# A change to a kernel

A Trainium2 kernel in Tile. Each change is traced through the code before it is run; then its result is given, and at the end why.

## The inputs

From the reference program:

~~~python
D_MODEL = 1024
BATCH = 1
SEQ = 256
DEPTH = 2
A_HEADS = 8
A_HEAD_DIM = 64
A_WIDTH = A_HEADS * A_HEAD_DIM
DILATED_PATTERNS = ((128, 1), (512, 4), (2048, 16))
A_HALF_STEPS = 64
A_BLOCK = 64
REL_BUCKETS = 32
REL_MAX_DISTANCE = 1024
B_HEADS = 4
B_KEY_DIM = 128
B_VAL_DIM = 256
B_K_WIDTH = B_HEADS * B_KEY_DIM
B_V_WIDTH = B_HEADS * B_VAL_DIM
B_GATE_RANK = 16
B_GATE_NORMALIZER = 16.0
C_HEADS = 12
C_HEAD_DIM = 128
C_WIDTH = C_HEADS * C_HEAD_DIM
MIX_WIDTH = A_WIDTH + B_V_WIDTH
AB_IN_WIDTH = 3 * A_WIDTH + 2 * B_K_WIDTH + B_V_WIDTH + 2 * B_GATE_RANK + MIX_WIDTH
C_IN_WIDTH = 5 * C_WIDTH
CHUNK = 32
N_EVEN = (DEPTH + 1) // 2
N_ODD = DEPTH // 2
NORM_EPS = 1e-5
DEEPNORM_ALPHA = (2 * DEPTH) ** 0.25
DEEPNORM_BETA = (8 * DEPTH) ** -0.25
DN_HEADS = 8
DN_DK = 64
DN_DV = 64
DN_CHUNK = 64
CONV_W = 4
DN_QKV = DN_HEADS * (2 * DN_DK + DN_DV)
NSA_HEADS = 8
NSA_GROUPS = 2
NSA_HPG = NSA_HEADS // NSA_GROUPS
NSA_DH = 64
CMP_LEN = 32
CMP_STRIDE = 16
SEL_LEN = 64
def setup_inputs(seed=0):
    out = dict(first_inputs(seed))
    for name, value in second_inputs(seed + 1).items():
        if name != "x":
            out[name + "_2"] = value
    return out
def setup_inputs(seed=0):
    import zlib
    import numpy as np
    out = dict(_drawn_inputs(seed))
    spreads = {}
    factors = {'gla_gate_up': 2.699,
     'gla_gate_bias': 4.956,
     'gla_norm': 7.85,
     'hgrn_lower_bounds': 8.0,
     'hgrn_norm': 8.0,
     'rel_bias': 8.0,
     'b_ada_2': 3.366,
     'norm_mix_2': 2.7,
     'dn_norm_2': 6.5,
     'cmp_pos_2': 7.676,
     'q_norm_2': 8.0,
     'k_norm_2': 8.0,
     'norm_ffn_2': 4.588}
    for name, (base, spread) in spreads.items():
        noise = np.random.default_rng([zlib.crc32(name.encode()), seed]).standard_normal(out[name].shape)
        drawn = base * np.exp(spread * noise) if base else spread * noise
        out[name] = jnp.asarray(drawn.astype(out[name].dtype))
    for name, factor in factors.items():
        out[name] = (out[name] * factor).astype(out[name].dtype)
    return out
~~~

## The kernel

This version passes the check below. Parts that the changes do not touch are left out, as marked.

~~~python
import math
from contextlib import ExitStack
import numpy as np
import concourse.bass as bass
import concourse.tile as tile
from concourse import mybir
from concourse._compat import with_exitstack
import concourse._compat as _compat
def _quiet(msg, *args, **kwargs):
    pass
_compat.warn_once_per_call_stack = _quiet
_compat.log.warn_once_per_call_stack = _quiet
# ... lines 13 to 15 left out
except Exception:
    pass
# ... lines 18 to 20 left out
I32 = mybir.dt.int32
U8 = mybir.dt.uint8
AF = mybir.ActivationFunctionType
OP = mybir.AluOpType
AX = mybir.AxisListType.X
# ... lines 26 to 63 left out
        off[k] = (cols, v.shape[1])
        cols += v.shape[1]
    arr = np.concatenate([np.asarray(v, np.float32) for v in c.values()], 1)
    rel = np.arange(512) - 255
    cnt = (np.abs(rel) <= 64).astype(int) + (rel % 4 == 0) + (rel % 16 == 0)
    t5 = np.zeros((40, 512), np.float32)
    t5[_t5_bucket(rel), np.arange(512)] = 1.0
    t5[32:] = np.where(cnt > 0, np.log(np.maximum(cnt, 1)), -BIG)[None]
    return np.ascontiguousarray(arr, np.float32), off, t5
class Net:
    def __init__(self, ctx, tc, a, out, dump=None):
        self.ctx, self.tc, self.nc, self.a, self.out = ctx, tc, tc.nc, a, out
        self.dumps = dump or {}
        nc = self.nc
        self.ring = {}
        E = ctx.enter_context
        self.cp = E(tc.tile_pool(name="cst", bufs=1))
        self.xp = E(tc.tile_pool(name="xres", bufs=1))
# ... lines 82 to 88 stand in the diff
        self.op = E(tc.tile_pool(name="operand", bufs=1))
        self.pl = E(tc.tile_pool(name="plin", bufs=3, space=PS))
        self.pm = E(tc.tile_pool(name="pmix", bufs=2, space=PS))
        self.pn = E(tc.tile_pool(name="pmix2", bufs=3, space=PS))
        arr, off, _ = _consts()
        self.ident = self.cp.tile([128, 128], F32, name="ident")
        nc.sync.dma_start(out=self.ident, in_=a["cst"][:, 0:128])
        pi = self.posi = self.cp.tile([128, 3], I32, name="posi")
        nc.gpsimd.memset(pi, 0)
        pos = a["positions_2"]
        nc.gpsimd.dma_start(out=pi[:, 0:2], in_=pos[0].rearrange("(t p) -> p t", p=128))
        nc.gpsimd.dma_start(out=pi[:15, 2:3], in_=pos[0, 31:256:16].rearrange("(c o) -> c o", o=1))
        ct = self.cp.tile([128, arr.shape[1] - 128], F32, name="cst")
        nc.gpsimd.dma_start(out=ct, in_=a["cst"][:, 128:])
        self.c = {k: ct[:, o - 128:o - 128 + n] for k, (o, n) in off.items() if k != "ident"}
        self.kv = (1e-5, 1e-6, 1.0, 0.0, 1.0 / D, 1.0 / 256, 1.0 / 128)
        kc = self.kc = self.cp.tile([128, 8], F32, name="kc")
        for i, v in enumerate(self.kv):
# ... lines 107 to 120 left out
    def warm(self, ps, cols, n=3, prev=None):
        for _ in range(n):
# ... lines 123 to 136 left out
    def ts(self, out, a, s1, s2, op0, op1=None):
        if op1 is None:
            return self.nc.vector.tensor_scalar(out, a, s1, None, op0=op0)
        return self.nc.vector.tensor_scalar(out, a, s1, s2, op0=op0, op1=op1)
# ... lines 141 to 148 left out
    def pbank(self):
        return self.pm.tile([128, 512], F32, name="pm")
    def nbank(self):
        return self.pn.tile([128, 512], F32, name="pn")
    def set_lnexp(self):
        i = self.nc.scalar.preload_act_table_set(LN_EXP)
        self.tc.keep_in_program_order(i)
    def rsqrt(self, out, in_, scale, eps, pool):
        t = pool.tile(list(in_.shape), F32, name="rsq")
        self.ts(in_, in_, scale, eps, OP.mult, OP.add)
        self.act(out, in_, AF.Ln)
        self.act(out, out, AF.Exp, scale=-0.5)
        self.tt(t, out, out, OP.mult)
        self.tt(t, t, in_, OP.mult)
        self.ts(t, t, -0.5, 1.5, OP.mult, OP.add)
        self.tt(out, out, t, OP.mult)
    def split(self, hi, lo, raw, behind=None, tt=None):
        i = self.act(hi, raw)
# ... lines 167 to 172 stand in the diff
            wr, tag = self.wpools[0][self.wcount % len(self.wpools[0])], "wr"
        self.wcount += 1
        raw = wr.tile([128, 2048], F32, name="wr", tag=tag)
        raw = raw[:, :nk * ncol].rearrange("p (k c) -> p k c", k=nk)
        self.wdma = self.nc.sync.dma_start(out=raw, in_=src)
        self.behind(self.wdma, self.wafter)
        return raw
    def wtile(self, w, k0, nk, c0, ncol, src=None):
        if src is None:
            src = w[k0 * 128:(k0 + nk) * 128, c0:c0 + ncol].rearrange("(k p) c -> p k c", p=128)
        raw = self.wload(src, nk, ncol)
        out = []
        step = max(1, 1024 // ncol)
        for k in range(0, nk, step):
            n = min(step, nk - k)
            wp = self.wpools[1][self.scount // 3 % len(self.wpools[1])]
            hi = wp.tile([128, 1024], F32R, name="wh")[:, :n * ncol].rearrange("p (k c) -> p k c", k=n)
            lo = wp.tile([128, 1024], F32R, name="wl")[:, :n * ncol].rearrange("p (k c) -> p k c", k=n)
            ia = self.act(hi, raw[:, k:k + n, :])
            self.scount += 1
            pool = self.moe_on and (self.wcount <= 1 or self.scount % 8 == 0)
            iv = (self.ptt if pool else self.tt)(lo, raw[:, k:k + n, :], hi.bitcast(F32), OP.subtract)
            if self.moe_on and 2 < self.wcount < 6:
# ... lines 196 to 198 left out
            for i in range(n):
                out.append((hi[:, i, :], lo[:, i, :]))
# ... lines 201 to 218 left out
    def lin_fm(self, X, w, c0, ncols, KT, epi):
        for j in range(0, ncols, 256):
            ps = self.pl.tile([128, 2, 256], F32, name="pl")
            for k0 in range(0, KT, 8):
                nk = min(8, KT - k0)
                W = self.wtile(w, k0, nk, c0 + j, 256)
                for k in range(nk):
                    for m in range(2):
                        c = slice(m * 128, m * 128 + 128)
                        self.mm3(ps[:, m, :], (W[k][0][:, c], W[k][1][:, c]), X(k0 + k),
                                 k0 + k == 0 and m == 0, k0 + k == KT - 1 and m == 1)
            epi(j // 128, ps)
    def lin_tm(self, X, w, c0, ncols, KT, epi, step=512):
        for j in range(0, ncols, step):
            nw = min(step, ncols - j)
            pss = [self.pl.tile([128, 512], F32, name="pl") for _ in range(2)]
            for k0 in range(0, KT, 4):
                nk = min(4, KT - k0)
                W = self.wtile(w, k0, nk, c0 + j, nw)
                for k in range(nk):
                    kt = k0 + k
                    xh, xl = X(kt)
# ... lines 241 to 245 left out
    def hilo(self):
        hi = self.op.tile([128, 8, 256], F32R, name="xTh")
        lo = self.op.tile([128, 8, 256], F32R, name="xTl")
        return hi, lo, lambda k: (hi[:, k, :], lo[:, k, :])
    def pair(self, pool, use, dtype=F32):
        if use in self.ring:
            self.ring[use].append(self.ring[use].pop(0))
            return self.ring[use][-1]
        tag, bufs = self.tags.get(use, (use, 2))
        return pool.tile([128, 2, 256], dtype, name=use, tag=tag, bufs=bufs)
    def feat_sum(self, pool, tag, on, out, first, last):
        st = [0, None]
        def add(v):
# ... lines 259 to 261 left out
            elif n < 3:
                t = self.pair(pool, tag) if n == 1 else acc
# ... lines 264 to 266 left out
            if n >= 2:
                for i in range(2):
                    self.sumd = self.mm(out, on, (acc if n == 2 else v)[:, i, :], first and n == 2 and i == 0,
                                        last and n == 3 and i == 1, skip_group_check=True)
        return add
    def load_x(self, pool):
# ... lines 273 to 277 left out
        hi, lo, X = self.hilo()
        self.xf = self.xp.tile([128, 8, 256], F32, name="xf")
        for f in range(0, 8, 2):
# ... lines 281 to 284 left out
            self.split(hi[:, f:f + 2, :], lo[:, f:f + 2, :], ps)
            self.ptt(self.xf[:, f:f + 2, :], hi[:, f:f + 2, :].bitcast(F32), lo[:, f:f + 2, :].bitcast(F32), OP.add)
        return X
    def layer_ab(self):
        nc, tc, a = self.nc, self.tc, self.a
        with ExitStack() as cx:
# ... lines 291 to 293 left out
            X = self.load_x(p1)
# ... lines 295 to 303 left out
            pt = self.pbank()
# ... lines 305 to 307 left out
            self.ts(tb, tb, 8.0, None, OP.mult)
            tbd = self.dp.tile([8, 512], F32, name="tbd")
            nc.gpsimd.dma_start(out=tbd, in_=tb)
            def lin_vb(c0, n):
                self.lin_tm(X, w, 2560 + c0, n, 8, lambda c, n, T, ps: self.act(vb[:, T, c0 + c:c0 + c + n], ps),
# ... lines 313 to 317 left out
            self.lin_fm(X, w, 1536, 512, 8, lambda m, ps: self.act(qb[:, m:m + 2, :], ps, scale=128 ** -0.5))
            self.lin_fm(X, w, 2048, 512, 8, lambda m, ps: self.act(kb[:, m:m + 2, :], ps))
            pt = self.pbank()
# ... lines 321 to 331 left out
            for hh in range(2):
                for d in range(2):
                    pz = self.pm.tile([128, 2, 256], F32, name="pm")
                    ab = p1.tile([128, 2, 256], F32, name="lga", bufs=2)
                    for i in range(2):
# ... lines 337 to 341 left out
                        self.ts(lg[:, d, h, :], pz[:, i, :], b, 0.0, OP.add, OP.min)
# ... lines 343 to 357 left out
            self.lin_fm(X, w, 3616, 512, 8, lambda m, ps: self.silu_ps(g[:, m:m + 2, :], ps))
# ... lines 359 to 361 left out
            self.lin_fm(X, w, 0, 512, 8, lambda m, ps: self.act(qa[:, m:m + 2, :], ps))
            self.lin_fm(X, w, 512, 512, 8, lambda m, ps: self.act(ka[:, m:m + 2, :], ps))
            self.lin_tm(X, w, 1024, 512, 8, lambda c, n, T, ps: self.act(va[:, T, :], ps))
# ... lines 365 to 371 left out
            for h in range(4):
                self.lin_fm(X, w, 4128 + 256 * h, 256, 8,
                            lambda m, ps: self.silu_ps(g[:, 4 + 2 * h:6 + 2 * h, :], ps))
                po = self.nbank().rearrange("p (a b) -> p a b", a=2)
# ... lines 376 to 383 left out
    def layer_c(self):
        nc, tc, a = self.nc, self.tc, self.a
        with ExitStack() as cx:
# ... lines 387 to 389 left out
            hi, lo, X = self.hilo()
            self.apply_ln(p2, 0, hi, lo)
# ... lines 392 to 409 left out
            self.ts(om, l1, -1.0, 1.0, OP.mult, OP.add)
# ... lines 411 to 413 left out
            for gr in range(3):
# ... lines 415 to 419 left out
                def epi_f(d):
                    def epi(m, ps):
                        self.sig(f[:, d, m:m + 2, :], ps)
                        for i in range(2):
                            h = gr * 4 + m + i
                            self.ts(f[:, d, m + i, :], f[:, d, m + i, :], om[:, h:h + 1], l1[:, h:h + 1],
# ... lines 426 to 434 left out
                self.lin_fm(X, w, 1536 + c0, 512, 8, epi_f(0))
                self.lin_fm(X, w, 3072 + c0, 512, 8, epi_f(1))
                self.lin_fm(X, w, c0, 512, 8, epi_silu(q, 128 ** -0.5))
                self.lin_tm(X, w, 4608 + c0, 512, 8, lambda c, n, T, ps: self.act(v[:, T, :], ps))
# ... lines 439 to 441 left out
                for hh in range(2):
                    sl = slice(2 * hh, 2 * hh + 2)
                    A = scan.group(q[:, sl, :], f[:, 0, sl, :], f[:, 1, sl, :], lf[:, 0, sl, :], lf[:, 1, sl, :], 1.0)
                    if hh == 0:
                        self.lin_fm(X, w, 6144 + c0, 512, 8, epi_silu(g, 1.0))
                    po = self.nbank().rearrange("p (a b) -> p a b", a=2)
# ... lines 448 to 455 left out
    def load_cols(self, pool, src, n, tag, rtag=None):
        t = pool.tile([n, 128], F32, name=tag + "r", tag=rtag or tag + "r")
        self.nc.gpsimd.dma_start(out=t, in_=src)
        ps = self.pbank()
# ... lines 460 to 463 left out
    def attn_a(self, p2, tbd, qa, ka, va, hp):
# ... lines 465 to 468 left out
        for i in range(2):
# ... lines 470 to 472 left out
            bts.append(bt)
            pss.append(self.pn.tile([128, 2, 256], F32, name="pn"))
# ... lines 475 to 480 left out
        for ps in pss:
# ... lines 482 to 484 left out
            nc.vector.tensor_reduce(out=mx, in_=ps, op=OP.max, axis=AX)
            self.ts(mx, mx, -0.125, None, OP.mult)
# ... lines 487 to 489 left out
            for T in range(2):
                self.ts(s[:, T, :], s[:, T, :], z[:, 2 + T:3 + T], None, OP.mult)
# ... lines 492 to 497 left out
            pTs.append(pT)
        po = self.nbank()
# ... lines 500 to 504 left out
    def head_norm(self, p2, po, nv, gain, gate, yh, yl, ones, joint, eps=None, raw=None):
# ... lines 506 to 524 left out
    def out_ln(self, pool, Y, w):
        alpha = float(np.float32(4.0 ** 0.25))
        pss = self.nbank().rearrange("p (a b) -> p a b", a=2)
        on = self.ones(1.0 / D)
        s1 = self.feat_sum(pool, "lns1", on, pss[:, 0, :], True, False)
        s2 = self.feat_sum(pool, "lns2", on, pss[:, 1, :], False, True)
        def epi(m, ps):
            z = self.xf[:, m:m + 2, :]
            self.stt(z, z, alpha, ps, OP.mult, OP.add)
            sq = self.pair(pool, "lnsq")
# ... lines 535 to 537 left out
        self.lin_fm(Y, w, 0, D, 12, epi)
# ... lines 539 to 542 left out
        self.ts(rs, rs, 0.0, None, OP.max)
# ... lines 544 to 546 left out
    def apply_ln(self, pool, layer, hi=None, lo=None, then=None):
        g, b = self.lnc[:, layer * 8:layer * 8 + 8], self.lnc[:, 16 + layer * 8:24 + layer * 8]
        bc = lambda t: t[:, None, :].to_broadcast([128, 2, 256])
        for f in range(0, 8, 2):
            x = self.xf[:, f:f + 2, :]
            t = self.pair(pool, "lnt")
            self.tt(t, x, bc(self.rs), OP.mult)
            self.tt(t, t, bc(self.mr), OP.subtract)
            for i in range(2):
                k = dict(scale=g[:, f + i:f + i + 1], bias=b[:, f + i:f + i + 1])
                if hi is not None:
                    self.act(hi[:, f + i, :], t[:, i, :], AF.Identity, **k)
                if i:
                    self.ts(x[:, i, :], t[:, i, :], k["scale"], k["bias"], OP.mult, OP.add)
                else:
                    self.act(x[:, i, :], t[:, i, :], AF.Identity, **k)
            if hi is not None:
                self.tt(lo[:, f:f + 2, :], x, hi[:, f:f + 2, :].bitcast(F32), OP.subtract)
            if then:
                then(f, x)
    def square_sum(self, pool, pss, direct=False):
        on = self.ones(1.0 / D)
        add = self.feat_sum(pool, "rms1", on, pss, True, True)
        n = [0]
        def f(x):
            sq = self.pair(pool, "lnsq")
# ... lines 573 to 583 left out
    def residual(self, pool, gate, direct=False):
        pss = self.nbank()[:, :256]
        add = self.square_sum(pool, pss, direct)
# ... lines 587 to 592 left out
    def apply_rms(self, pool, sc, sh, hi, lo):
        for f in range(0, 8, 2):
            u = self.pair(pool, "lnt")
            for i in range(2):
                k = f + i
                self.stt(u[:, i, :], self.xf[:, k, :], sc[:, k:k + 1], self.rs, OP.mult, OP.mult)
                self.act(hi[:, k, :], u[:, i, :], AF.Identity, bias=sh[:, k:k + 1])
                self.stt(lo[:, k, :], u[:, i, :], sh[:, k:k + 1], hi[:, k, :].bitcast(F32), OP.add, OP.subtract)
# ... lines 601 to 614 left out
    def ada_first(self):
        w, o0 = self.a["w_ada_2"][0], None
        for r in range(6):
            o = self.ada_bias(self.aw, 0, r)
            acc = self.aw.tile([128, 1024], F32, name="adacc", bufs=1)
            for k in range(8):
                for h in range(2):
# ... lines 622 to 624 left out
                    if k == 0:
                        i = self.ts(acc[:, c], raw, self.cs[:, 0:1], None, OP.mult)
# ... lines 627 to 643 left out
    def ada_dve(self, pool):
        w = self.a["w_ada_2"][1]
        for r in range(6):
            o = self.ada_bias(pool, 1, r)
            acc = pool.tile([128, 1024], F32, name="ada2", bufs=2)
            for k in range(8):
                raw = pool.tile([128, 1024], F32, name="adar", bufs=4)
                self.nc.sync.dma_start(out=raw, in_=w[k * 128:k * 128 + 128, r * 1024:(r + 1) * 1024])
                if k == 0:
                    i = self.ts(acc, raw, self.cs[:, 0:1], None, OP.mult)
# ... lines 654 to 656 left out
                if k == 7:
                    ps = self.nbank()[:, :256]
# ... lines 659 to 670 left out
    def prep_mod(self, l, r0, n, i):
# ... lines 672 to 674 left out
        ps = self.pbank()
# ... lines 676 to 688 left out
    def angles(self, pool):
# ... lines 690 to 695 left out
        for i in range(3):
            self.ts(ang[:, i, :], self.c["inv"], pf[:, i:i + 1], None, OP.mult)
# ... lines 698 to 704 left out
        for o, ph in ((self.cos, 0.25), (self.sin, 0.0)):
            self.ts(n, ang, 1.0 / tp, ph, OP.mult, OP.add)
            self.ts(n, n, MG, None, OP.add)
            self.ts(n, n, MG, None, OP.subtract)
# ... lines 709 to 711 left out
            self.ts(r, r, ph * tp, 3.14159, OP.add, OP.min)
            self.ts(r, r, -3.14159, None, OP.max)
# ... lines 714 to 723 left out
    def mixer(self, l):
        nc, tc, a = self.nc, self.tc, self.a
        with ExitStack() as cx:
# ... lines 727 to 734 left out
            hi, lo, X = self.hilo()
            if l == 0:
                pss = self.nbank()[:, :256]
                add = self.square_sum(p2, pss, True)
                self.apply_ln(p2, 1, then=lambda f, x: add(x))
                self.rms_stats(pss)
            self.apply_rms(p2, scm, mod[:, 0:8], hi, lo)
            w = a["w_in_2"][l]
            dq = p0.tile([128, 8, 256], F32, name="dq")
            dv = p1.tile([128, 4, 256], F32, name="dv")
            def conv(m0, ps):
                for i in range(2):
                    m = m0 + i
                    y = p2.tile([128, 256], F32, name="cvy")
                    self.act(y, ps[:, i, :], scale=cw[:, 36 + m:37 + m])
                    for j in range(3):
                        d = 3 - j
                        self.stt(y[:, d:], ps[:, i, :256 - d], cw[:, j * 12 + m:j * 12 + m + 1], y[:, d:],
                                 OP.mult, OP.add)
                    o = dq[:, m, :] if m < 8 else dv[:, m - 8, :]
                    self.sig(o, y)
                    self.tt(o, o, y, OP.mult)
# ... lines 757 to 767 stand in the diff
            mg = [p0.tile([128, 8, 256], F32, name="mg%d" % i, tag=("dq", "mg")[i]) for i in range(2)]
            def gate(i):
                self.lin_fm(X, w, 3368 + i * 1024, 1024, 8, lambda m, ps: self.sig(mg[i][:, m:m + 2, :], ps))
            def branch_b(m, ps):
                g = mg[1][:, m:m + 2, :]
                self.tt(g, g, ps, OP.mult)
            def branch_a(m, ps):
                g = mg[0][:, m:m + 2, :]
                self.tt(g, g, ps, OP.mult)
                (self.tt if m == 6 else self.ptt)(g, g, mg[1][:, m:m + 2, :], OP.add)
                self.split(yh[:, m:m + 2, :], yl[:, m:m + 2, :], g)
            gate(1)
            gate(0)
            self.lin_fm(ob, a["w_ob_2"][l], 0, 1024, 4, branch_b)
            oah = p0.tile([128, 4, 256], F32R, name="oah", tag="nqT")
            oal = p0.tile([128, 4, 256], F32R, name="oal", tag="nkT")
            self.split(oah, oal, oa)
            yh, yl, Y = self.hilo()
            self.lin_fm(lambda k: (oah[:, k, :], oal[:, k, :]), a["w_oa_2"][l], 0, 1024, 4, branch_a)
        return Y
    def delta(self, l, p1, p2, dq, dv, tm, z):
# ... lines 789 to 798 left out
        be = p1.tile([128, 2, 8], F32, name="dbe")
# ... lines 800 to 815 left out
        self.ts(b64, c["blk64"], 1.0 / 64, None, OP.mult)
# ... lines 817 to 825 left out
        for hp in range(4):
            dds = []
            for h in (2 * hp, 2 * hp + 1):
                gt = p2.tile([128, 2, 128], F32, name="dgt")
                for T in range(2):
                    self.ts(gt[:, T, :], c["gt"], g[:, T, h:h + 1], None, OP.mult)
# ... lines 832 to 839 left out
                dds.append(dd)
            rows = [slice(64 * i, 64 * i + 64) for i in range(2)]
            p0 = [self.pm.tile([128, 2, 256], F32, name="pm") for _ in range(2)]
# ... lines 843 to 848 left out
            p_1 = [self.pm.tile([128, 2, 128], F32, name="pm") for _ in range(2)]
# ... lines 850 to 855 left out
            for h in (2 * hp, 2 * hp + 1):
# ... lines 857 to 859 left out
                nc.vector.tensor_reduce(out=cb[:, :, h], in_=bd.rearrange("p t b j -> p t j b"), op=OP.add, axis=AX)
# ... lines 861 to 906 left out
    def solve(self, p1, p2, dv, z, A0, UA1, W32, dn, b64, inv32):
        nc = self.nc
        V = p1.tile([128, 2, 512], F32, name="dV")
        for T in range(2):
            ps = self.pbank()
# ... lines 912 to 915 left out
        X = p1.tile([128, 2, 512], F32, name="dX", tag="dv")
        Rt = p1.tile([128, 512], F32, name="dRt", tag="cbl")
        for n in range(8):
            T, cc = divmod(n, 4)
            r = slice(32 * cc, 32 * cc + 32)
            if T:
                pq = [self.pbank()[:, :256] for _ in range(2)]
            else:
                ps = self.pbank()
                pq = ps[:, :256], ps[:, 256:]
            for q in range(2):
                cq = slice(q * 256, q * 256 + 256)
                src = V[:, T, :]
                if cc:
                    for h in range(4 * q, 4 * q + 4):
                        xc = slice(h * 64, h * 64 + 64)
                        u = A0(h)[0:32 * cc, 1, r] if T == 0 else UA1[0:32 * cc, h, 1, r]
                        self.mm(pq[q][r, (h % 4) * 64:(h % 4) * 64 + 64], u, X[0:32 * cc, T, xc])
# ... lines 934 to 938 left out
                self.act(X[r, T, cq], pq[q][r, :])
            if n == 0:
                inv32(1)
            if n == 3:
                ps = self.pbank()
                for q in range(2):
                    cq = slice(q * 256, q * 256 + 256)
                    for h in range(4 * q, 4 * q + 4):
                        xc = slice(h * 64, h * 64 + 64)
                        self.mm(ps[:, xc], A0(h)[:, 1, 128:256], X[:, 0, xc])
                    self.tt(V[:, 1, cq], V[:, 1, cq], ps[:, cq], OP.subtract)
            if cc == 3:
                sl = slice(T * 128, T * 128 + 128)
                po, pr = (t().rearrange("p (a b) -> p a b", a=4) for t in ((self.nbank, self.nbank), (self.pbank, self.pbank))[T])
                for h in range(8):
                    xc = slice(h * 64, h * 64 + 64)
                    o = po[64 * (h % 2):64 * (h % 2) + 64, h // 2, :]
                    self.mm(o, X[:, 0, xc], A0(h)[:, 0, sl], True, T == 0)
                    if T:
                        self.mm(o, X[:, 1, xc], UA1[:, h, 0, :], False, True)
# ... lines 959 to 966 left out
    def compress(self, l, kv, p1, p2, tm, col, pos):
# ... lines 968 to 971 left out
        ps = self.pn.tile([128, 2, 256], F32, name="pn")
# ... lines 973 to 979 left out
        for g in range(2):
            nc.vector.tensor_tensor(
                out=bl[:, :, g, :],
                in0=bass.AP(tensor=xx.tensor, offset=xx.offset + g * 256, ap=[list(xx.ap[0]), [2, 16], [16, 15]]),
                in1=pos[:, :, None].to_broadcast([128, 16, 15]), op=OP.add)
        ph = self.nbank()
# ... lines 986 to 998 left out
    def rope(self, out, src, cos, sin, m1, m2):
        P, n, _ = src.shape
# ... lines 1001 to 1006 left out
    def nsa(self, l, p1, p2, tm):
# ... lines 1008 to 1010 left out
        pp = self.nbank()
# ... lines 1012 to 1018 left out
        pk = self.nbank()
# ... lines 1020 to 1028 left out
        nc.vector.tensor_reduce(out=ss, in_=kt, op=OP.add, axis=AX)
# ... lines 1030 to 1034 left out
        pk = self.nbank()
# ... lines 1036 to 1041 left out
        pv = self.nbank()
# ... lines 1043 to 1046 left out
        wr = p1.tile([128, 12, 64], F32, name="nwr")
# ... lines 1048 to 1050 left out
        self.ts(wr[:, 0:8, :], qn[:, None, :].to_broadcast([128, 8, 64]), -0.125, None, OP.mult)
# ... lines 1052 to 1057 left out
        for T in range(2):
# ... lines 1059 to 1066 left out
            nc.vector.tensor_reduce(out=ss, in_=m1, op=OP.add, axis=AX)
# ... lines 1068 to 1073 left out
            ps = self.nbank()
# ... lines 1075 to 1077 left out
            ps = self.nbank()
# ... lines 1079 to 1084 left out
        pc = [self.pn.tile([128, 2, 4, 16], F32, name="pn") for _ in range(2)]
# ... lines 1086 to 1101 left out
        nc.vector.tensor_reduce(out=st[:, 0, :], in_=s2, op=OP.max, axis=AX)
# ... lines 1103 to 1106 left out
        nc.vector.tensor_reduce(out=st[:, 1, :], in_=s2, op=OP.add, axis=AX)
        self.ts(st[:, 1, :], st[:, 1, :], 1e-30, None, OP.max)
# ... lines 1109 to 1113 left out
        ps = self.pn.tile([128, 2, 256], F32, name="pn")
# ... lines 1115 to 1121 left out
        def scores(hp, b):
            grp = hp // 2
            rows = [slice(64 * i, 64 * i + 64) for i in range(2)]
            pss = [self.pn.tile([128, 4, 128], F32, name="pn") for _ in range(2)]
# ... lines 1126 to 1134 left out
            for i, ps in enumerate(pss):
                mn = p2.tile([128, 2], F32, name="nmn", bufs=4)
                z = p2.tile([128, 2], F32, name="nz", bufs=4)
                nc.vector.tensor_reduce(out=mn[:, 0:1], in_=ps[:, 0, :], op=OP.min, axis=AX)
                nc.vector.tensor_reduce(out=mn[:, 1:2], in_=ps[:, 1:3, :], op=OP.min, axis=mybir.AxisListType.XY)
                P = p2.tile([128, 3, 128], F32, name="nP")
# ... lines 1141 to 1144 left out
                self.ts(P[:, 0, :], P[:, 0, :], z[:, 0:1], None, OP.mult)
                self.ts(P[:, 1:3, :], P[:, 1:3, :], z[:, 1:2], None, OP.mult)
                pt = self.pn.tile([128, 4, 128], F32, name="pn")
# ... lines 1148 to 1151 left out
                out.append(PT)
            return out
        def heads():
            for hp in range(4):
                grp = hp // 2
                PT = [scores(hp, b) for b in range(2)]
                po = self.nbank()[:, :256]
                for i in range(2):
                    j = 32 * (2 * hp + i - 4 * grp)
                    self.mm(po[64 * i:64 * i + 64], vc[j:j + 15, grp, :], pcT[j:j + 15, grp, :], True, False, **f)
                for b in range(2):
                    vcol = (912 if b == 0 else 1168) + grp * 64
                    for i in range(2):
                        self.mm(po[64 * i:64 * i + 64], tm[:, 0, vcol:vcol + 64],
                                PT[b][i][:, 0:2, :].rearrange("p a c -> p (a c)"), False, False, **f)
                    for i in range(2):
                        self.mm(po[64 * i:64 * i + 64, 128:256], tm[:, 1, vcol:vcol + 64], PT[b][i][:, 2, :],
                                False, b == 1, **f)
                self.split(oh[:, hp, :], ol[:, hp, :], po)
        return lambda k: (oh[:, k, :], ol[:, k, :]), heads
    def ffn_dense(self, l, Y):
        nc, tc, a = self.nc, self.tc, self.a
        with ExitStack() as cx:
# ... lines 1175 to 1179 left out
            for _ in self.hook0:
                pass
# ... lines 1182 to 1184 left out
            self.lin_fm(Y, a["w_out_2"][l], 0, D, 8, epi)
            end()
            hi, lo, X = self.hilo()
            self.apply_rms(p2, scf, mod[:, 8:16], hi, lo)
            w1, w3, w2 = a["w1_dense_2"][0], a["w3_dense_2"][0], a["w2_dense_2"][0]
            py = [(self.pbank, self.nbank)[i // 2]().rearrange("p (a b) -> p a b", a=2) for i in range(4)]
            NF = 3584 // 256
# ... lines 1192 to 1200 left out
            for j in range(NF):
                s = p2.tile([128, 2, 256], F32, name="fs")
                self.lin_fm(X, w1, j * 256, 256, 8, lambda m, ps: self.act(s, ps, AF.Silu))
                self.lin_fm(X, w3, j * 256, 256, 8, lambda m, ps: self.tt(s, s, ps, OP.mult))
                sh_ = p2.tile([128, 2, 256], F32R, name="fsh")
                sl_ = p2.tile([128, 2, 256], F32R, name="fsl")
                self.split(sh_, sl_, s)
                if last:
                    down(*last)
                last = (j, sh_, sl_)
            down(*last)
            for _ in self.hook:
                pass
            self.hook = None
            self.set_lnexp()
            epi, end = self.residual(p2, mod[:, 24:32], True)
            for i in range(4):
                epi(2 * i, py[i])
            end()
            self.hold = [2 * 2, self.sqd, self.resd]
    def moe(self, l, Y):
        nc, tc, a, c = self.nc, self.tc, self.a, self.c
        NE, NF = 8, 3584
# ... lines 1224 to 1230 stand in the diff
            wr2 = cx.enter_context(tc.tile_pool(name="wraw2", bufs=6))
            p1 = cx.enter_context(tc.tile_pool(name="e1", bufs=1))
            p2 = cx.enter_context(tc.tile_pool(name="e2", bufs=2))
            wp2 = cx.enter_context(tc.tile_pool(name="wsplit2", bufs=3))
            mod, sc = self.prep_mod(l, 2, 4, 1)
            sh = mod[:, 8:16]
            wr = self.router
            wrs = p1.tile([128, 8, 8], F32, name="ewrs")
            self.tt(wrs, wr, sc[:, :, None].to_broadcast([128, 8, 8]), OP.mult)
            gf = self.mod_row(p1, l, 5)
            shw = p1.tile([128, 8], F32, name="eshw")
            ps = self.pbank()
            for k in range(8):
                self.mm(ps[:, :8], sh[:, k:k + 1].to_broadcast([128, 128]), wr[:, k, :], k == 0, k == 7)
            self.act(shw, ps[:, :8])
            id2 = p1.tile([128, 64], F32, name="eid2")
            self.tt(id2, self.ident[:, 0:64], self.ident[:, 64:128], OP.add)
# ... lines 1248 to 1256 left out
            xh, xl, _ = self.hilo()
            ss = p1.tile([128, 2, 4], F32, name="ess")
            pg = self.nbank()
# ... lines 1260 to 1277 left out
            A_, B_ = self.wr, wr2
            self.wpools, self.wcount = ([A_, B_, B_, B_], [self.wp]), 0
            self.lin_fm(Y, a["w_out_2"][l], 0, D, 8, epi)
            rs = p1.tile([128, 2], F32, name="ers")
            nc.vector.tensor_reduce(out=rs, in_=ss, op=OP.add, axis=AX)
# ... lines 1283 to 1294 left out
            for r in range(2):
                nc.vector.tensor_reduce(out=m[:, r, :], in_=lg, op=OP.max, axis=AX)
# ... lines 1297 to 1303 left out
            mask = p1.tile([128, 2, 8], F32, name="emask")
            maskb = p1.tile([128, 2, 8], BF16, name="emaskb")
            self.tt(maskb, oh[:, 0], oh[:, 1], OP.add)
            self.tt(mask, oh[:, 0], oh[:, 1], OP.add)
            pr = self.pbank()
# ... lines 1309 to 1313 left out
            rk = p1.tile([128, 3, 8], F32, name="erk")
            self.act(rk, pr[:, :24].rearrange("p (t e) -> p t e", t=3))
# ... lines 1316 to 1319 left out
            self.ts(zz, wt[:, 1, :], 1.0, None, OP.add)
# ... lines 1321 to 1323 left out
            for T in range(2):
                self.ts(comb[:, T, :], oh[:, 0, T, :], wt[:, 0, T:T + 1], None, OP.mult)
                self.stt(comb[:, T, :], oh[:, 1, T, :], wt[:, 1, T:T + 1], comb[:, T, :], OP.mult, OP.add)
            self.wafter, self.moe_on = self.wdma, True
            self.wpools, self.wcount, self.scount = ([B_, B_, B_, B_, B_, A_, A_, B_], [wp2, self.wp]), 0, 0
            A, B = (A_, "wr"), (B_, "wr")
            self.wfirst = [B, B, B, (p1, "eg2"), (p1, "ey"), A, A, B, B, B] * 4
# ... lines 1331 to 1342 left out
            def by_count():
                io = c["iota"][:, 0:8]
                key = p1.tile([128, 8], F32, name="ekey")
                self.stt(key, rk[:, 2, :], 8.0, io, OP.mult, OP.subtract)
                nc.vector.memset(key[:, 0:1], 1.0e6)
                big = p1.tile([128, 2, 8, 8], F32, name="ebig", tag="eyr", bufs=2)
                b8 = [128, 8, 8]
                self.tt(big[:, 0], key[:, None, :].to_broadcast(b8), key[:, :, None].to_broadcast(b8), OP.is_gt)
                pos = p1.tile([128, 8], F32, name="epos")
                nc.vector.tensor_reduce(out=pos, in_=big[:, 0], op=OP.add, axis=AX)
                sel = p1.tile([128, 8, 8], F32, name="esel", tag="ewrs")
                self.tt(sel, pos[:, None, :].to_broadcast(b8), io[:, :, None].to_broadcast(b8), OP.is_equal)
                out = []
                for i, v in enumerate((rk[:, 0:2, :], mask, comb)):
                    big = p1.tile([128, 2, 8, 8], F32, name="ebig", tag="eyr", bufs=2)
                    for T in range(2):
                        self.tt(big[:, T], v[:, T, None, :].to_broadcast(b8), sel, OP.mult)
                    o = p1.tile([128, 2, 8], F32, name="esrt%d" % i)
                    nc.vector.tensor_reduce(out=o.rearrange("p t r -> p (t r)"),
                                            in_=big.rearrange("p t r e -> p (t r) e"), op=OP.add, axis=AX)
                    out.append(o)
                st = p1.tile([1, 2, 8, 8], F32, name="est", tag="eyr", bufs=2)
                for i, v in enumerate((rk[0:1, 2, :], io[0:1])):
                    self.tt(st[:, i], v[:, None, :].to_broadcast([1, 8, 8]), sel[0:1], OP.mult)
                sn = p1.tile([1, 16], F32, name="esn")
# ... lines 1368 to 1380 stand in the diff
                ne = 128 * n_e
                oht = pp.tile([128, 2, 256], F32R, name="eoht", bufs=1)
                for T in range(2):
                    for i, e in enumerate(es):
                        w = cap[e]
                        for c0 in range(i * 128, i * 128 + 128, w):
                            lo = self.ts(oht[:, T, c0:c0 + w], c["iota"][:, :w], rank[:, T, e:e + 1],
                                         mask[:, T, e:e + 1], OP.is_equal, OP.mult)
                if es[0] == 0:
                    self.chain = done, lo
                o32 = oht.bitcast(F32)
                gs = []
                for e in es:
                    if cap[e] == 128:
                        g = p1.tile([128, 2, 8, 128], F32R, name="eg%d" % (e % 3))
                        gs.append((g[:, 0], g[:, 1]))
                    else:
                        gs.append(p1.tile([128, 8, 64], F32, name="egf", tag="eg%d" % (e % 3)))
                res = []
                self.pair_out = gs, res
                for f in range(0, 8, 2):
# ... lines 1402 to 1413 left out
                    self.ts(u[:, 1, :], ps[:, 1, :], sc[:, f + 1:f + 2], sh[:, f + 1:f + 2], OP.mult, OP.add)
                    for i, e in enumerate(es):
                        v = u[:, :, i * 128:i * 128 + cap[e]]
                        if cap[e] == 128:
# ... lines 1418 to 1421 left out
                for i in range(n_e):
                    ps = self.pbank()
# ... lines 1424 to 1427 left out
                    res.append(ohT)
                    yield
            def combine(pp, py, ohT, e, last):
                y = p1.tile([128, 2, D], F32R, name="ey")
                yh, yl = y[:, 0], y[:, 1]
                for hf in range(2):
# ... lines 1434 to 1437 left out
                    for T in range(2):
                        ps = self.pbank()
# ... lines 1440 to 1444 left out
                        self.stt(v, ps.rearrange("p (a b) -> p a b", a=2), combs[:, T, e:e + 1],
# ... lines 1446 to 1450 left out
            HB, HP = CB // 2, 64
            def gate_split(ps):
                s = p2.tile([128, CB], F32, name="es", bufs=1)
# ... lines 1454 to 1456 left out
            def hidden_split(s, ps):
# ... lines 1458 to 1460 left out
                def turn():
                    ah = p2.tile([128, NK, 128], F32R, name="eah", bufs=1)
                    al = p2.tile([128, NK, 128], F32R, name="eal", bufs=1)
                    for k0 in range(0, NK, 4):
                        n = min(4, NK - k0)
                        pt = self.pbank()
                        for k in range(n):
                            self.tr(pt[:, k * 128:k * 128 + 128], s[:, (k0 + k) * 128:(k0 + k) * 128 + 128])
                        v = pt[:, :n * 128].rearrange("p (k s) -> p k s", k=n)
                        self.split(ah[:, k0:k0 + n, :], al[:, k0:k0 + n, :], v)
                    return ah, al
                return turn
            def gate_f32(ps):
                s = p2.tile([128, CB], F32, name="es", bufs=1)
# ... lines 1475 to 1477 left out
            def hidden_f32(s, ps):
                gu = [s, p2.tile([128, CB], F32, name="esu", tag="eal", bufs=1)]
                for h in range(2):
                    self.ts(hcol(gu[1])[:, h * HP:h * HP + HP, :], bcol(ps[h]), 1.0, None, OP.mult)
                def turn():
                    pt = [self.pbank()[:, :NK * 64] for _ in range(2)]
# ... lines 1484 to 1492 left out
            def up(e, w, j, X, first):
                ps = [self.pl.tile([128, 512], F32, name="pl")[:, :HB] for _ in range(2)]
                for k0 in range(0, 8, 2):
                    if cap[e] == 128:
                        W = self.wtile(w, k0, 2, j * CB, CB)
                        for k in range(2):
                            if k0 and k == 0:
                                next(first, None)
                            for h in range(2):
                                c = slice(h * HB, h * HB + HB)
                                self.mm3(ps[h], (X[0][:, k0 + k, :], X[1][:, k0 + k, :]), (W[k][0][:, c], W[k][1][:, c]),
                                         k0 + k == 0, k0 + k == 7)
                    else:
                        W = self.wload(w[k0 * 128:k0 * 128 + 256, j * CB:j * CB + CB].rearrange("(k p) c -> p k c", p=128),
                                       2, CB)
                        for h in range(2):
                            for k in range(2):
# ... lines 1510 to 1517 stand in the diff
                        nk = min(2, NK - k0)
                        if cap[e] == 128:
                            W = self.wtile(None, 0, nk, 0, 1024, rows[:, k0:k0 + nk, :])
                            for n in range(2 * nk):
                                k, hf = n // 2, n % 2
                                cs = slice(hf * 512, hf * 512 + 512)
                                self.mm3(py[hf], (H[0][:, k0 + k, :], H[1][:, k0 + k, :]), (W[k][0][:, cs], W[k][1][:, cs]),
                                         j == 0 and k0 + k == 0, j == NJ - 1 and k0 + k == NK - 1)
                        else:
                            W = self.wload(rows[:, k0:k0 + nk, :], nk, 1024)
                            for hf in range(2):
                                for k in range(nk):
                                    g = (j * NK + k0 + k) % 2
                                    n = j * NK + k0 + k
                                    self.mm(py[hf][64 * g:64 * g + 64], H[:, k0 + k, :], W[:, k, hf * 512:hf * 512 + 512],
                                            n < 2, n >= NJ * NK - 2, skip_group_check=True)
                def flush():
# ... lines 1535 to 1545 stand in the diff
                        nxt = pair(p2, groups.pop(0), rank, mask, (self.pbank,)) if groups else iter(())
                    i = e % 2 if e > 1 else 0
                    w1, w3, w2 = (a[n][0, ids[e]] for n in ("w1_moe_2", "w3_moe_2", "w2_moe_2"))
                    py = None
                    for j in range(NJ):
                        start = first if e == j == 0 else iter(())
                        gate, hidden = (gate_split, hidden_split) if cap[e] == 128 else (gate_f32, hidden_f32)
                        s = gate(up(e, w1, j, gs[i], start))
                        turn = hidden(s, up(e, w3, j, gs[i], iter(())))
                        flush()
                        for _ in start:
                            pass
                        for _ in range(2):
                            next(nxt, None)
                        if py is None:
                            py = [self.nbank() for _ in range(2)]
                        H = turn()
                        pending.append(lambda args=(py, w2, e, j, H, e == NE - 1 and j == NJ - 1): down(*args))
                    pending.append(lambda py=py, r=res[i], e=e: combine(p2, py, r, e, e == NE - 1))
# ... lines 1565 to 1573 stand in the diff
                self.ts(rk2[:, :, :NB], rks[:, :, :NB], 128.0, None, OP.subtract)
                self.ts(rk2[:, :, NB:], rks[:, :, NB:], 64.0, None, OP.subtract)
                experts(rk2, rk2, masks, masks)
class Scan:
    def __init__(self, net, p1, cx):
        self.n = net
        nc = net.nc
        self.p1 = p1
        self.p2 = cx.enter_context(net.tc.tile_pool(name="scan2", bufs=1))
        self.mF = p1.tile([128, 512], F32, name="mF")
        nc.gpsimd.memset(self.mF, 1.0)
        nc.gpsimd.memset(self.mF.rearrange("p (c i) -> p c i", i=32)[:, :, 0:1], 0.0)
        self.bm = p1.tile([128, 2, 32], U8, name="bm")
        for i in range(2):
            nc.vector.tensor_copy(out=self.bm[:, i, :], in_=net.c["bwd32"])
        self.Y = p1.tile([128, 2, 3, 2, 16], F32, name="scY")
        nc.gpsimd.memset(self.Y, 0.0)
    def group(self, q, kf, kb, gf, gb, gs):
        n, nc, p1, p2 = self.n, self.n.nc, self.p1, self.p2
# ... lines 1593 to 1600 left out
        P = nc.gpsimd
# ... lines 1602 to 1626 left out
        for d in range(2):
# ... lines 1628 to 1638 left out
            for kind, w in ((1, 1), (2, 2), (3, 4)):
                for i, src, dst in ((0, Qi, Q), (1, Ki, K)):
# ... lines 1641 to 1645 left out
                    nb = [128, 8 // w, w, 32]
                    if w == 1:
                        n.tt(o[:, :, 0, :], v[:, :, 0, :], f.to_broadcast([128, 8, 32]), OP.mult)
                    else:
                        n.tt(o, v, f[:, :, :, None].to_broadcast(nb), OP.mult)
                    dst[kind, d] = o.rearrange("p y c i -> p y (c i)")
        pB = n.nbank()[:, :128].rearrange("p (h t c) -> p h t c", h=2, t=2)
        out = []
        for h in range(2):
# ... lines 1655 to 1673 left out
            out.append(A)
# ... lines 1675 to 1680 left out
_INS = [
# ... lines 1682 to 1685 left out
    "w2_dense_2", "w_router_2", "w1_moe_2", "w3_moe_2", "w2_moe_2",
# ... lines 1687 to 1697 left out
def kernel(**inputs):
# ... lines 1699 to 1702 left out
    cst, _, t5 = _consts()
# ... lines 1704 to 1714 left out
~~~

## The check

Each version is built for the chip and then run in the instruction-level simulator with its race detector on. The run must end, and the outputs must be finite and agree with the reference within bounds. A version can fail by a data race, a semaphore race, a deadlock, NaN or inf, wrong values, a read of memory that it has not written, or a refusal by the build. The simulator fills memory that was never written with NaN and refuses most reads of bytes that still belong to an earlier tile. Tile gives a tile its slot at its first write; tiles of one tag take their slots in the order in which the code first writes them, while other ready work may be reordered; a deadlock over slots is found when the kernel is built.

## Change 1, to the kernel above

~~~diff
--- before.py
+++ after.py
@@ -82,7 +82,7 @@
         self.wr = E(tc.tile_pool(name="wraw", bufs=2))
         self.wp = E(tc.tile_pool(name="wsplit", bufs=3))
         self.hook = self.hold = self.hook0 = None
-        self.wafter, self.moe_on, self.wfirst = None, False, []
+        self.wafter, self.moe_on, self.wfirst, self.wpre = None, False, [], []
         self.wpools, self.wcount, self.scount = ([self.wr], [self.wp]), 0, 0
         self.ap = E(tc.tile_pool(name="ada", bufs=1))
         self.dp = E(tc.tile_pool(name="scratch", bufs=1, space=DR))
@@ -167,6 +167,8 @@
         self.behind(i, behind)
         return (tt or self.tt)(lo, raw, hi.bitcast(F32), OP.subtract)
     def wload(self, src, nk, ncol):
+        if self.wpre:
+            return self.wpre.pop(0)
         if self.wfirst:
             wr, tag = self.wfirst.pop(0)
         else:
@@ -757,11 +759,11 @@
             tm = p1.tile([128, 2, 1320], F32, name="tm")
             z = p0.tile([128, 4, 256], F32, name="dz")
             self.ring = {}
-            self.lin_fm(X, w, 0, 1024, 8, conv)
             self.lin_tm(X, w, 2048, 1320, 8, lambda c, n, T, ps: self.act(tm[:, T, c:c + n], ps), step=440)
             ob, heads = self.nsa(l, p1, p2, tm)
+            self.lin_fm(X, w, 0, 1024, 8, conv)
+            heads()
             solve = self.delta(l, p1, p2, dq, dv, tm, z)
-            heads()
             self.lin_fm(X, w, 1024, 512, 8, lambda m, ps: conv(m + 8, ps))
             self.lin_fm(X, w, 1536, 512, 8, lambda m, ps: self.silu_ps(z[:, m:m + 2, :], ps))
             oa = solve()
@@ -1224,7 +1226,7 @@
         CB = 896
         NK = CB // 128
         NJ = NF // CB
-        NB = 5
+        NB, LO = 5, 2
         cap = [128] * NB + [64] * (NE - NB)
         outd = self.out[0].rearrange("(t p) d -> p t d", p=128)
         with ExitStack() as cx:
@@ -1368,13 +1370,19 @@
                 nc.vector.tensor_reduce(out=sn, in_=st.rearrange("p i r e -> p (i r) e"), op=OP.add, axis=AX)
                 ids = p1.tile([1, 8], I32, name="eids")
                 nc.vector.tensor_copy(out=ids, in_=sn[:, 8:16])
+                more = p1.tile([1, 2], F32, name="emore")
+                self.ts(more, sn[:, LO:NB:2], 64.5, None, OP.is_gt)
+                mos = p1.tile([1, 1], F32, name="emos")
+                moi = p1.tile([1, 1], I32, name="emoi")
+                nc.vector.tensor_reduce(out=mos, in_=more, op=OP.add, axis=AX)
+                nc.vector.tensor_copy(out=moi, in_=mos)
                 self.ts(sn[:, NB:8], sn[:, NB:8], 64.0, None, OP.add)
                 cmx = p1.tile([1, 1], F32, name="ecmx")
                 cmi = p1.tile([1, 1], I32, name="ecmi")
                 nc.vector.tensor_reduce(out=cmx, in_=sn[:, 0:8], op=OP.max, axis=AX)
                 nc.vector.tensor_copy(out=cmi, in_=cmx)
                 SP = (mybir.EngineType.SP,)
-                return out, cmi, [0] + [nc.values_load(ids[0:1, r:r + 1], engines=SP, min_val=0, max_val=7)
+                return out, cmi, moi, [0] + [nc.values_load(ids[0:1, r:r + 1], engines=SP, min_val=0, max_val=7)
                                         for r in range(1, NE)]
             def pair(pp, es, rank, mask, banks):
                 n_e = len(es)
@@ -1510,8 +1518,8 @@
                                 self.mm(ps[h][64 * k:64 * k + 64], X[:, k0 + k, :], W[:, k, h * HB:h * HB + HB],
                                         k0 == 0, k0 == 6, skip_group_check=True)
                 return ps
-            def experts(rank0, rank, mask0, mask):
-                pending = []
+            def experts(rank0, rank, mask0, mask, lo=0, hi=NE, pending=()):
+                pending = list(pending)
                 def down(py, w2, e, j, H, end):
                     rows = w2[j * CB:j * CB + CB, :].rearrange("(p k) d -> p k d", k=NK)
                     for k0 in range(0, NK, 2):
@@ -1535,11 +1543,14 @@
                     for f in pending:
                         f()
                     pending.clear()
-                groups = [[0], [1], [2, 3], [4, 5], [6, 7]]
-                first = pair(p2, groups.pop(0), rank0, mask0, (self.pbank, self.nbank))
+                groups = [g for g in ([0], [1], [2, 3], [4, 5], [6, 7]) if lo <= g[0] < hi]
+                first = pair(p2, groups.pop(0), rank0, mask0, (self.pbank, self.nbank) if lo == 0 else (self.pbank,))
                 next(first)
                 nxt = iter(())
-                for e in range(NE):
+                if lo:
+                    for _ in first:
+                        pass
+                for e in range(lo, hi):
                     if e < 2 or e % 2 == 0:
                         gs, res = self.pair_out
                     if e == 0 or e % 2 == 1:
@@ -1565,9 +1576,33 @@
                     if e == 0 or e % 2 == 1:
                         for _ in nxt:
                             pass
-                flush()
-            (rks, masks, combs), cmi, ids = by_count()
-            experts(rk, rks, mask, masks)
+                if hi == NE:
+                    flush()
+                else:
+                    pending.pop(0)()
+                return pending
+            (rks, masks, combs), cmi, moi, ids = by_count()
+            left = experts(rk, rks, mask, masks, 0, LO)
+            early = []
+            for n, k0 in (("w1_moe_2", 0), ("w1_moe_2", 2), ("w1_moe_2", 4), ("w1_moe_2", 6), ("w3_moe_2", 0),
+                          ("w3_moe_2", 2)):
+                early.append(self.wload(a[n][0, ids[LO]][k0 * 128:k0 * 128 + 256, 0:CB]
+                                        .rearrange("(k p) c -> p k c", p=128), 2, CB))
+            more = nc.values_load(moi[0:1, 0:1], min_val=0, max_val=2)
+            counts = self.wcount, self.scount
+            def rest(nb):
+                cap[:] = [128] * nb + [64] * (NE - nb)
+                self.wpre = list(early)
+                self.wcount, self.scount = counts
+                experts(rks, rks, masks, masks, LO, NE, left)
+            with tc.If(more < 1) as few:
+                rest(2)
+            with few.Else():
+                with tc.If(more < 2) as some:
+                    rest(4)
+                with some.Else():
+                    rest(5)
+            cap[:] = [128] * NB + [64] * (NE - NB)
             cnt = nc.values_load(cmi[0:1, 0:1], min_val=0, max_val=S + 64)
             with tc.If(cnt > 128):
                 rk2 = p1.tile([128, 2, 8], F32, name="rk2")
~~~

### Trace

1. The hunks in order.
   - `wpre` is added as an empty list.
   - `wload` returns `self.wpre.pop(0)` when the list is not empty, before any pool or counter is touched.
   - The mixer issues `lin_tm` into `tm`, then `nsa`, then `conv` into `dq`, then `heads()`, then `delta`.
   - `LO = 2` is added.
   - `by_count` gains `more` [1,2], `mos` and `moi`, and returns `moi`.
   - `experts` takes `lo, hi, pending`, filters its groups, and returns `pending`.
   - The call site runs experts 0 and 1, loads six `early` tiles, and emits `rest(2)`, `rest(4)` and `rest(5)` in three exclusive branches. It touches tag `wr` (pools of 2 and 6), PSUM tags `pn` (3), `pm` (2) and `pl` (3), and tags `eg*`, `ey` and `es`.

2. Mixer order. Does `heads()` read anything that is now written later? Its printed reads are `vc`, `pcT`, `tm` and `PT`, and it writes `oh`, `ol`. `tm` is filled by the `lin_tm` placed above it, and the other names come from `nsa`, which also precedes it. `dq` is written by `conv` for m below 8 before `delta(... dq, dv, tm, z)`. `dv` and `z` keep their old place before `solve()`. The bodies of `nsa` and `delta`, with their shared tags, are partly left out. The printed lines show nothing that fails here.

3. `more`. `sn[:, LO:NB:2]` is indices 2 and 4, shape [1,2], matching the tile. The line comes before `self.ts(sn[:, NB:8], ...)` adds 64, and indices 2 and 4 would not be touched by that anyway. Counts are sorted in descending order, so the sum is 0 when rank 2 has at most 64 rows, 1 when rank 2 has more and rank 4 does not, and 2 otherwise. The matching branches are `rest(2)`, `rest(4)` and `rest(5)`. With sum 1, rank 3 may have more or fewer than 64 and gets capacity 128, which is safe. The reduction is F32, and the copy into `moi` converts 0, 1 or 2 exactly. `more` and `mos` are written before they are read.

4. The `experts` split. With lo=0, hi=2, groups are [[0],[1]]. At e=0 `nxt` becomes the generator for [1] and is drained. At e=1 groups are empty, so `nxt = iter(())`. After the loop, pending is [down(e=1, j=3), combine(e=1)]. `pending.pop(0)()` runs the last down, and `left` = [combine(e=1)]. With lo=2, groups are [[2,3],[4,5],[6,7]]; `first` is advanced and drained; e=2 takes `self.pair_out`. At e=3 and e=5 the next groups are taken. At e=7 nothing remains, and the final `flush()` runs. The values are consistent.

5. `early` against its consumers. Expert 2 at j=0 calls `up` on w1 with k0=0,2,4,6, then on w3 with k0=0,2: six pops in the order of the `early` list, of shape [128,2,896] in both capacity paths. The w3 loads at k0=4,6 come from the pools. `rest` refills `wpre` with `list(early)` each time and resets `wcount, scount`. At the end the list is empty, so the later `cnt > 128` path is unaffected. `cap[:]` is restored too. The data is right.

6. Capacity 64 for group [2,3] under nb=2. `oht` gets w=64 twice in each 128 columns, as for [6,7]. `gs` uses `egf` under tags eg2 and eg0. `i = e % 2` selects 0 and 1. The pending combine is for e=1, whose capacity stays 128 in all branches. No shape disagrees.

7. Lifetimes across the branches. The two `nbank` tiles in `py` for e=1 are written before the If, and `combine(p2, py, r, e, ...)` reads them. `left` holds that closure, and `pending = list(pending)` copies it in each `rest`, so the reading code is emitted three times: in the If body, in the inner If body, and in the inner Else. A tile's release depends on all its accessors. Question: what can be released inside the first body?

8. Run `rest(2)` by hand. `pn` has `bufs=3`. Two slots hold `py` of expert 1. Expert 2, j=0: `flush()` runs combine, the first of three reads of those two tiles. Then `py = [self.nbank() for _ in range(2)]` wants two slots, and the first down writes them. One slot is free. The second needs the release of an expert 1 `py` tile. That release also depends on the reads emitted in `rest(4)` and `rest(5)`, in blocks that follow this one. An If is scheduled as one discrete unit, so instructions of the Else cannot be moved into it. The release stands after the Else, and the Else stands after this block, which cannot finish without the slot.

9. Does anything printed break the cycle? The capacity change does not alter `py`: every expert takes two banks of the same tag. `pair` was switched to `(self.pbank,)` for lo=2, which spares `pn` for the gather but not for expert 2's accumulators. No copy of `py` is made before the If, since only `down` is popped there and combine remains.

10. The same pattern holds for `early`. Six of the eight `wr` slots (2 in `self.wr`, 6 in `wr2`) are taken by tiles read in all three branches. Within `rest(2)`, experts 2 to 7 need many loads, for example two more for w3 and then four for `down` at j=0. With six slots held until after the Else, only two slots circulate at most. The pool rotation `[B_, B_, B_, B_, B_, A_, A_, B_]` soon asks for B_ (`wr2`) several times in a row. Depending on the wcount phase, at least four of the six early tiles lie in B_. That leaves at most two B_ slots, which can recycle, so this point is tight or slow rather than certainly stuck. The stuck point is `pn` in step 8. The `ohT` tile passed to combine is held in the same way; its tag depth is in a left-out line.

11. Remaining points. `values_load(moi...)` has bounds 0 to 2, matching step 3. `ids[LO]` is loaded on SP only, and the early loads are issued from `nc.sync`, so that agrees. The fallback `cnt > 128` rewrites the output after the branches, as before.

12. Weighing. The mixer order, counts, branch choice and prefetch data all close. The open fault is the slot cycle: expert 1's `py` tiles are read in branches that exclude each other at run time but lie one after another for releases, while the first branch needs two of three `pn` slots. It holds on every schedule if releases wait on accessors in all branches. The doubt is that the builder may track slots separately per branch, which the Trainium skill does not say. The forecast is a deadlock over slots found at build.

Verdict before the run: it deadlocks (chance of passing: 42 in 100).

### Result

The version deadlocked.

~~~text
DeadlockException: Deadlock detected!
Tile eoht_19442 (needed by I-19443, InstTensorScalarPtr from kernel.py::140) is waiting for a slot of tag 'eoht' (without tag= or offset=, a tile's tag is its name) of pool 'e2' (bufs=1); all of that tag's slots are held by eoht_18519.
Tile ehf_18213 (needed by I-18214, InstActivation from kernel.py::126) is waiting for a slot of tag 'eah' of pool 'e2' (bufs=1); all of that tag's slots are held by ehf_18114.
Tile wr_18181 (needed by I-18182, InstDMACopy from kernel.py::179) is waiting for a slot of tag 'wr' (without tag= or offset=, a tile's tag is its name) of pool 'wraw2' (bufs=6); all of that tag's slots are held by wr_17921, wr_17923, wr_17925, wr_17927, wr_17929, wr_18175.
Tile pn_18097 (needed by I-18179, InstMatmult from kernel.py::142) is waiting for a slot of tag 'pn' (without tag= or offset=, a tile's tag is its name) of pool 'pmix2' (bufs=3); all of that tag's slots are held by pn_16992, pn_16993, pn_18096.
If the tiles on a line above must be live at the same time, raise bufs= for their tag or give some of them another tag.
  line 1746, in kernel: with _tile.TileContext(nc, schedule_with_timeline_sim=True) as tc:
~~~

## Trying a fix

Steps 7 and 8 found this fault: `pn_16992` and `pn_16993` are expert 1's `py`, still owed to the combine copied into all three branches, and `pn_18097` gets no third slot. The `wr`, `eah` and `eoht` waits follow. A repair must run that combine once, before the If.

~~~diff
--- before.py
+++ after.py
@@ -1577,8 +1577,5 @@
                         for _ in nxt:
                             pass
-                if hi == NE:
-                    flush()
-                else:
-                    pending.pop(0)()
+                flush()
                 return pending
             (rks, masks, combs), cmi, moi, ids = by_count()
~~~

`flush()` runs the last down and the combine of expert 1 before the If, so `left` is empty and all three `pn` slots are free inside it. The `early` tiles stay held: 96 loads precede them, so five sit in `wraw2` and one in `wraw`, leaving one circulating slot in each. Every load is read before the next is needed, so one slot should suffice. Left-out lines and nested branches, which no run has yet exercised, remain the risk. Chance of passing: 72 in 100.

The patched version passed the check.

The run confirms that finishing expert 1's `combine` before the `If` frees the build, and that the six shared `early` tiles, with one slot left in each `wr` pool, do not block it; it was not run on a chip. The patch cures the fault for the check. It gives up the deferral of that `combine` behind expert 2's first `up` calls. The word "must" before the patch is too strict: a copy of `py` out of PSUM before the `If`, read by the three combines, would also release the two `pn` slots, though that was not run. `left` and the `pending` argument now carry nothing.

## Why change 1 failed

By Tile's rules a release depends on every accessor of the tile, and an `If` is scheduled as one unit, so a tile made before the branches and read in each of them keeps its slot at least until its reads in the last `Else`. Before the change a single call of `experts` emitted each deferred `combine` once, and the `cnt > 128` call made its own `py` tiles.

On a chip. The build stops while the instructions are being ordered, so no program exists and nothing reaches a chip.

The trace in hindsight. The forecast was right, and step 8 decided it. Step 3 is false in "Counts are sorted in descending order": `nc.vector.memset(key[:, 0:1], 1.0e6)` puts expert 0 first whatever its count. Only indices 1 to 7 are sorted, so the reading of 2 and 4 survives.

Step 10 left the "wcount phase" open, though the code gives it: two experts load 2·4·12 = 96 tiles and 96 % 8 = 0, so `early` takes five B_ slots and one A_ slot. One slot of each pool remains, and the patched version, which keeps all six tiles, shows that this does not block the build. Step 12's doubt about tracking per branch is settled by the deadlock. The depth for `ohT` rested on left-out lines.

To carry over. When a change puts reads of earlier tiles into `If`/`Else` bodies, as by emitting the same deferred work in several of them, list each tile made before the branches and read in them: it holds its slot through every one of those bodies, whichever branch runs, so check that each of them fits in the slots left of every such tag.
